# A change to a kernel

A Trainium2 kernel in raw Bass for eight cores. Each change is traced through the code before it is run; then its result is given, and at the end why.

## The inputs

From the reference program:

~~~python
D_MODEL = 1024
BATCH = 8
SEQ = 2048
DEPTH = 1
EPS = 1e-6
MLA_HEADS = 8
MLA_NOPE = 64
MLA_ROPE = 32
MLA_VDIM = 64
MLA_Q_RANK = 384
MLA_KV_RANK = 256
MLA_QK = MLA_NOPE + MLA_ROPE
MLA_WIDTH = MLA_HEADS * MLA_VDIM
ROPE_THETA = 10000.0
Q_BLOCK = 128
GLA_HEADS = 4
GLA_DK = D_MODEL // 2
GLA_DV = D_MODEL
GLA_HK = GLA_DK // GLA_HEADS
GLA_HV = GLA_DV // GLA_HEADS
GLA_GATE_RANK = 16
GLA_GATE_NORM = 16.0
GLA_CHUNK = 64
SPLITS = (MLA_Q_RANK, MLA_KV_RANK, MLA_ROPE, MLA_WIDTH,
          GLA_DK, GLA_DK, GLA_DV, GLA_GATE_RANK, GLA_DV,
          D_MODEL, D_MODEL)
D_IN = sum(SPLITS)
def setup_inputs(seed: int = 0) -> dict:
    key = jax.random.key(seed)
    ks = jax.random.split(key, 20)
    def w(k, shape, fan_in):
        return jax.random.normal(k, shape, jnp.float32) * fan_in ** -0.5
    def gain(k, shape):
        return 1.0 + 0.02 * jax.random.normal(k, shape, jnp.float32)
    x = jax.random.normal(ks[0], (BATCH, SEQ, D_MODEL), jnp.float32)
    positions = (jnp.arange(SEQ, dtype=jnp.int32)[None, :]
                 + jax.random.randint(ks[1], (BATCH, 1), 0, 64, dtype=jnp.int32))
    return {
        'x': x,
        'positions': positions,
        'g_in': gain(ks[2], (DEPTH, D_MODEL)),
        'w_in': w(ks[3], (DEPTH, D_MODEL, D_IN), D_MODEL),
        'g_q': gain(ks[4], (DEPTH, MLA_Q_RANK)),
        'w_uq': w(ks[5], (DEPTH, MLA_Q_RANK, MLA_HEADS * MLA_QK), MLA_Q_RANK),
        'g_kv': gain(ks[6], (DEPTH, MLA_KV_RANK)),
        'w_ukv': w(ks[7], (DEPTH, MLA_KV_RANK, MLA_HEADS * (MLA_NOPE + MLA_VDIM)), MLA_KV_RANK),
        'w_gla_gate': w(ks[8], (DEPTH, GLA_GATE_RANK, GLA_DK), GLA_GATE_RANK),
        'b_gla_gate': 0.01 * jax.random.normal(ks[9], (DEPTH, GLA_DK), jnp.float32),
        'g_gla': gain(ks[10], (DEPTH, GLA_HV)),
        'w_proj_mla': w(ks[11], (DEPTH, MLA_WIDTH, D_MODEL), MLA_WIDTH),
        'w_proj_gla': w(ks[12], (DEPTH, GLA_DV, D_MODEL), GLA_DV),
        'w_out': w(ks[13], (DEPTH, D_MODEL, D_MODEL), D_MODEL),
        'g_final': gain(ks[14], (D_MODEL,)),
    }
~~~

## The kernel

This version passes the check below. Parts that the changes do not touch are left out, as marked.

~~~python
import math
import numpy as np
import concourse.bass as bass
import concourse.mybir as mybir
from concourse.bass_utils import run_bass_kernel_spmd
F32 = mybir.dt.float32
BF16 = mybir.dt.bfloat16
I32 = mybir.dt.int32
AF = mybir.ActivationFunctionType
ALU = mybir.AluOpType
DSZ = {F32: 4, BF16: 2, I32: 4}
S = 2048
D = 1024
NT = 16
NC4 = 4
EPS = 1e-6
DIN = 6320
C_CQ, C_CKV, C_KR, C_ZM, C_QG, C_KG, C_VG, C_ALR, C_ZG, C_GM, C_GG = (
    0, 384, 640, 672, 1184, 1696, 2208, 3232, 3248, 4272, 5296)
NXB = 4
NPT = 3
UNITS = 40
SCALE = 96.0 ** -0.5
TWO_PI = 2 * math.pi
C1 = 6.28125
C2 = TWO_PI - C1
class Arena:
    def __init__(self, nc, nbytes):
        self.t = nc.alloc_sbuf_tensor("arena", [128, nbytes // 4], F32)
        self.nbytes = nbytes
        self.top = 0
        self.views = {F32: self.t}
    def at(self, off, dtype, n):
        sz = DSZ[dtype]
        assert off % 4 == 0 and off + n * sz <= self.nbytes, ("SBUF arena overflow", off, n * sz, self.nbytes)
        if dtype not in self.views:
            self.views[dtype] = self.t.bitcast(dtype)
        return self.views[dtype][:, off // sz: off // sz + n]
    def tile(self, dtype, n, align=64):
        off = (self.top + align - 1) // align * align
        self.top = off + n * DSZ[dtype]
        return self.at(off, dtype, n)
class Banks:
    def __init__(self, nc):
        self.full = [nc.alloc_semaphore(f"bank{b}_full") for b in range(8)]
        self.drained = [nc.alloc_semaphore(f"bank{b}_drained") for b in range(8)]
        self.n_full = [0] * 8
        self.n_drained = [0] * 8
        self.of = {}
    def take(self, key, b, drains=1, fills=1):
        before = self.n_drained[b]
        self.n_full[b] += fills
        self.n_drained[b] += drains
        self.of[key] = (b, self.n_full[b], before, self.n_drained[b])
class Engine:
    def __init__(self, e):
        self.e = e
        self.seen = {}
    def wait_ge(self, sem, value):
        if value > self.seen.get(sem.name, 0):
            self.seen[sem.name] = value
            self.e.wait_ge(sem, value)
BLOCKS = ("qg", "kg", "vg0", "vg1", "zg0", "zg1", "zm", "wpm", "gm0", "gm1", "pg0", "gg0", "pg1", "gg1", "wo0", "wo1")
def r3(ap, a):
    return ap.rearrange("p (a b) -> p a b", a=a)
def k3(dram2d):
    return dram2d.rearrange("(kc p) n -> p kc n", p=128)
PIECES = {"lat": 8, "sm": 8, "X1": 3, "X2": 3, "q": 3, "k": 2, "v": 4, "qg": 8, "kg": 8}
def group(key):
    n = PIECES[key[0]]
    return [("F", key, k) for k in range(n)]
def order_front():
    def lat(c, j, k0, k1):
        return group(("lat", c, j))[k0:k1]
    def tensor(s):
        c, i = s // 4 - 1, s % 4
        if c < 0:
            return {1: [("rtr", 0, 0), ("rtr", 0, 1)], 2: [("rtr", 1, 0), ("rtr", 1, 1), ("rtr", 2, 0), ("rtr", 2, 1)],
                    3: [("rtr", 3, 0), ("rtr", 3, 1)]}.get(s, [])
        if c > 3:
            return [("ones", 3, 3), ("ones", 3, 4)] + group(("v", 0, 1))
        if i == 0:
            return group(("sm", c)) + ([("ones", c - 1, 3), ("ones", c - 1, 4)] if c else []) + lat(c, 0, 0, 4)
        first = {9: ("q", 0, 0), 10: ("X1", 0), 11: ("X2", 0), 13: ("k", 0, 0), 14: ("v", 0, 0), 15: ("X1", 1),
                 17: ("q", 0, 1), 18: ("X2", 1), 19: ("k", 0, 1)}
        mine = group(first[s]) if s in first else []
        if i == 1:
            return lat(c, 0, 4, 8) + lat(c, 1, 0, 4) + mine + lat(c, 1, 4, 8)
        if i == 2:
            return lat(c, 2, 0, 6) + mine + [("ones", c, 0)] + lat(c, 2, 6, 8) + lat(c, 3, 0, 4) + [("ones", c, 1)]
        return lat(c, 3, 4, 8) + mine + [("ones", c, 2)] + lat(c, 4, 0, 8)
    def scalar(s):
        c, i = s // 4 - 1, s % 4
        out = {9: [("ev", ("q", 0, 0))], 15: [("ev", ("v", 0, 0))], 17: [("ev", ("q", 0, 1))], 20: [("ev", ("v", 0, 1))]}.get(s, [])
        if i == 0:
            return ([("sq", c - 1, 3), ("sq", c - 1, 4)] if c > 0 else []) + ([("norm", 3, 4)] if c > 3 else []) + out
        if i == 1:
            return ([("norm", c - 1, 4)] if c > 0 else []) + ([("sq", c, 0)] if c >= 0 else []) + out
        if c < 0:
            return out
        if i == 2:
            return [("alr", c), ("sq", c, 1)] + out
        return [("sq", c, 2)] + out + [("norm", c, 2)]
    def vector(s):
        c, i = s // 4 - 1, s % 4
        out = {10: [("ropeA", 0)], 11: [("ropeB", 0)], 12: [("ropeC", 0)], 14: [("ev", ("k", 0, 0))], 15: [("ropeA", 1)],
               18: [("ropeB", 1)], 19: [("ropeC", 1)], 20: [("ev", ("k", 0, 1))]}.get(s, [])
        if i == 0:
            return ([("nlat", c - 1, 2)] if c > 0 else []) + out + ([("nlat", 3, 4)] if c > 3 else [])
        if i == 1:
            return ([("kr", c)] if c >= 0 else []) + ([("nlat", c - 1, 4)] if c > 0 else []) + out
        if c < 0:
            return out
        return ([("krope", c)] if i == 2 else []) + out
    out = [("xs", 0), ("xn", 0), ("xs", 1), ("xn", 1), ("xt", 0), ("sin", 0), ("xs", 2)]
    for s in range(NT + 5):
        pe = tensor(s)
        if s + 1 < NT:
            pe = pe[0:6] + [("xt", s + 1)] + pe[6:]
        x2 = [("xn", s + 2)] if s + 2 < NT else []
        x3 = [("xs", s + 3)] if s + 3 < NT else []
        act = ([("xc", s)] if s < NT else []) + ([("sin", 1)] if s == 0 else [])
        if s >= 4 and s % 4 == 3:
            act += scalar(s)[:-1] + x3 + scalar(s)[-1:]
        else:
            act += scalar(s) + x3
        dve = vector(s)
        out += pe + act + dve[0:1] + x2 + dve[1:]
        if s < 4:
            out += [("rtc",) + g[1:] for g in pe if g[0] == "rtr"]
    return out
def attention_units():
    return [(p, c, hh, k) for p in range(4) for c in range(NC4) for hh in range(2) for k in range(2 * c + 2)]
N_QKG = (5, 7, 8, 12)
def order_attention():
    units = attention_units()
    qkg = [(w, l, c) for c in range(NC4) for l in range(4) for w in ("qg", "kg")]
    out = []
    fill, done, cost, total = [], 0, 0.0, 1.0
    def weight(u):
        p, c, hh, k = units[u]
        return 0.6 + 0.6 if k == 2 * c + 1 else 1.0
    ends = [v for v, (p, c, hh, k) in enumerate(units) if k == 2 * c + 1]
    for u in range(len(units) + 5):
# ... lines 145 to 172 left out
def order_gates():
    chains = [(c, l) for c in range(NC4) for l in range(4)]
    out = []
    for i in range(2 * NT):
        out.append(("vg", i // 2, i % 2))
        if i % 2 == 0:
            j = i // 2
            out += [("gate",) + chains[j], ("gexp",) + chains[j], ("gln",) + chains[j], ("scan",) + chains[j]]
            if j > 0:
                out += [("gexps",) + chains[j - 1], ("gmul",) + chains[j - 1]]
    out += [("gexps",) + chains[-1], ("gmul",) + chains[-1]]
    return out
# ... lines 185 to 205 left out
def order_merge():
    return [(which, m, c) for which in ("ym", "yg") for m in range(8) for c in range(NC4)]
def build_program():
    nc = bass.Bass("TRN2", target_bir_lowering=False)
    def din(name, shape, dt=F32):
        return nc.dram_tensor(name, shape, dt, kind="ExternalInput").ap()
# ... lines 212 to 226 left out
    out_d = nc.dram_tensor("out", [S, D], F32, kind="ExternalOutput").ap()
    A = Arena(nc, 212736)
    psum = nc.alloc_psum_tensor("psum", [128, 4096], F32)
    psum_b = psum.bitcast(BF16)
    B = Banks(nc)
    def bank(i):
        return psum[:, i * 512:(i + 1) * 512]
    def bank2(i):
        return r3(psum[:, i * 512:(i + 2) * 512], 2)
    def bank_b(i):
        return psum_b[:, i * 1024:(i + 1) * 1024]
    hT = r3(A.tile(BF16, 8 * S), 8)
    slots = [A.tile(BF16, 4096) for _ in range(4)]
    off_oT = (A.top + 63) // 64 * 64
    oT = r3(A.tile(BF16, 4 * S), 4)
    junk = A.tile(BF16, D)
    ident_b = A.tile(BF16, 128)
    ident_f = A.tile(F32, 128)
    ones_b = A.tile(BF16, 128)
    maskb = A.tile(BF16, 128)
    mask01 = A.tile(BF16, 128)
    eps_t = A.tile(F32, 1)
    half_t = A.tile(F32, 1)
    mhalf = A.tile(F32, 2)
    lnq_t = A.tile(F32, 1)
    sign_t = A.tile(F32, 1)
    gq_t = A.tile(F32, 3)
    gkv_t = A.tile(F32, 2)
    ggl_t = A.tile(F32, 2)
    nbg_t = A.tile(F32, 4)
    dec = r3(A.tile(F32, 4 * NT), 4)
    posi = A.tile(I32, NT)
    posf = A.tile(F32, NT)
    freqrow = A.tile(F32, 16)
    st0 = A.tile(F32, 3 * NT)
    ss4 = [A.tile(F32, 6) for _ in range(2)]
# ... lines 263 to 265 left out
    o_cq, o_ckv, o_QR, o_wuq, o_wukv, o_qg, o_kg, o_end = 55296, 67584, 75776, 83968, 88576, 92672, 109056, 125440
    assert base + o_end <= A.nbytes, (base + o_end, A.nbytes)
    def at(off, dtype, n):
        return A.at(base + off, dtype, n)
# ... lines 270 to 272 left out
    V = [r3(at(o_V + 6144 * i, BF16, NT * 192), NT) for i in range(2)]
    PT = [r3(at(o_PT + 2048 * i, BF16, 1024), 2) for i in range(NPT)]
# ... lines 275 to 278 left out
    QR = [at(o_QR + 4096 * i, BF16, S) for i in range(2)]
    wuq = r3(at(o_wuq, BF16, 3 * 768), 3)
    wukv = r3(at(o_wukv, BF16, 2 * 1024), 2)
    qgT = r3(at(o_qg, BF16, 4 * S), 4)
    kgT = r3(at(o_kg, BF16, 4 * S), 4)
    cosT = A.at(off_oT, F32, S)
    sinT = A.at(off_oT + 8192, F32, S)
    rep = [at(o_Q + 8192, F32, S), at(o_K + 8192, F32, S)]
    ang = [at(o_QR + 2048 * i, F32, 512) for i in range(4)]
    ang_i = [at(o_QR + 2048 * i, I32, 512) for i in range(4)]
    sq = [at(o_V + 6144 + 1024 * i, BF16, 512) for i in range(4)]
    rtmp = [at(o_V + 10240 + 2048 * i, F32, 512) for i in range(4)]
    krope = at(o_rc, BF16, S)
    krt = [slots[i].bitcast(F32)[:, 1536:2048] for i in range(2)]
    xs = [at(o_qg + 4096 * i, F32, D) for i in range(NXB)]
    xn = [at(o_kg + 2048 * i, BF16, D) for i in range(2)]
    gin_bc = at(o_kg + 4096, F32, D)
    ropet = [at(o_kg + 8192 + 2048 * i, F32, 512) for i in range(4)]
    gA = [at(o_K + 2048 * i, F32, 512) for i in range(2)]
    gB = [at(o_K + 4096 + 2048 * i, F32, 512) for i in range(2)]
    gC = [at(o_K + 8192 + 2048 * i, F32, 512) for i in range(2)]
    rmask = at(o_K + 12288, F32, 512)
    kstt = [r3(at(o_K + 14336 + 512 * i, BF16, 256), 2) for i in range(2)]
    junk2 = [at(o_K + 15360 + 512 * i, BF16, 256) for i in range(2)]
    zu = [at(o_K + 1024 * i, BF16, 512) for i in range(3)]
    vg = r3(at(o_cq, BF16, NT * 1024), NT)
    Sbf = [[r3(at(o_wukv + 2048 * p + 1024 * i, BF16, 512), 2) for i in range(2)] for p in range(2)]
    zgT = r3(at(0, BF16, 8 * S), 8)
    Sst = [r3(at(32768 + 2048 * p, F32, 512), 2) for p in range(2)]
    AmT = [r3(at(36864 + 512 * i, BF16, 256), 2) for i in range(2)]
    kstT = [r3(at(37888 + 512 * i, BF16, 256), 2) for i in range(2)]
# ... lines 310 to 316 left out
    gfin_bc = at(o_cq + 24576, F32, D)
    slots.append(at(o_cq + 28672, BF16, 4096))
    fst = st0
    UN = attention_units()
    FRONT, ATTN, GATES, GLA, MERGE = order_front(), order_attention(), order_gates(), order_gla(), order_merge()
    NU = len(UN)
    ENDS = [u for u, (p, c, hh, k) in enumerate(UN) if k == 2 * c + 1]
    def unit_n0(u):
        p, c, hh, k = UN[u]
        return 256 if k == 2 * c + 1 else 0
    def block_of(u):
        p, c, hh, k = UN[u]
        return (p * NC4 + c) * 2 + hh
    def block_ends(u):
        p, c, hh, k = UN[u]
        return k == 2 * c + 1
    n_misc = 0
    IN_FRONT = [st[1] for st in FRONT if st[0] == "F" and st[2] == 0]
    for st in FRONT + ATTN:
        if st[0] == "xt":
            B.take(st, 2)
        elif st[0] == "rtr":
            B.take(st, n_misc % 2)
            n_misc += 1
        elif st[0] == "ones" and st[2] in (0, 3):
            B.take(("norm",) + (st[1], (2, 4)[st[2] // 3]), 0)
        elif st[0] == "F" and st[2] == 0:
            if st[1][0] == "lat":
                B.take(st[1], 3 + st[1][2])
            elif st[1][0] == "sm":
                B.take(st[1], 1, drains=2)
            elif st[1] in IN_FRONT:
                B.take(st[1], 0 if st[1] in (("q", 0, 0), ("q", 0, 1), ("k", 0, 0)) else 1)
            else:
                B.take(st[1], n_misc % 2)
                n_misc += 1
        elif st[0] == "S":
            B.take(st, 2 + 2 * (st[1] % 2))
        elif st[0] == "PV" and block_ends(st[1]):
            n = block_of(st[1])
            B.take(("O", n), 6 + n % 2, fills=0)
    evac = {}
    for st in GATES:
# ... lines 360 to 365 left out
    for st in GLA:
        if st[0] in ("zg", "zm"):
# ... lines 368 to 379 left out
    for n, st in enumerate(MERGE):
# ... lines 381 to 385 left out
    sem = nc.alloc_semaphore
# ... lines 387 to 391 left out
    W = {}
    def load(name, slot, after, kcn=8):
        n_loads[slot] += 1
        i = BLOCKS.index(name)
        W[name] = (slot, n_loads[slot], r3(slots[slot], kcn), slots[slot], wblk_d[i * 128:(i + 1) * 128, :], after)
    load("qg", 2, None)
    load("kg", 3, None)
    load("vg0", 0, ("lat", 3, 2))
    load("vg1", 1, ("sm", 3))
    load("zg0", 2, ("qg", 3, 3))
    load("zg1", 3, ("kg", 3, 3))
    load("zm", 0, ("vg", NT - 1, 0))
    load("wpm", 1, ("vg", NT - 1, 1), 4)
    load("gm0", 2, ("zg", 3, 3))
    load("gm1", 3, ("zg", 7, 3))
    load("pg0", 4, None)
    load("gg0", 0, ("zm", 3, 3))
    load("pg1", 1, ("y", "ym", 7, 3))
    load("gg1", 2, ("g", "ym", 3, 3))
    wcq = [r3(slots[0][:, 1024 * j:1024 * (j + 1)], 8) for j in range(3)]
    wckv = r3(slots[1][:, 0:2048], 8)
    wsm = r3(slots[1][:, 2048:3072], 8)
    g_const, v_const, g_vones, g_gcon = sem("g_const"), sem("v_const"), sem("g_vones"), sem("g_gcon")
    d_xs = [sem(f"d_xs{i}") for i in range(NXB)]
    d_gin, d_pos, d_small = sem("d_gin"), sem("d_pos"), sem("d_small")
    a_xss, g_xms, g_xrs, v_xn = sem("a_xss"), sem("g_xms"), sem("g_xrs"), sem("v_xn")
    v_ang, a_sin = sem("v_ang"), sem("a_sin")
    a_sq, p_ones, a_lln, a_lrs = sem("a_sq"), sem("p_ones"), sem("a_lln"), sem("a_lrs")
    v_w = sem("v_w")
    v_kr1, v_kr, v_qr = sem("v_kr1"), sem("v_kr"), sem("v_qr")
    d_k0 = [sem(f"d_k0_{c}") for c in range(NC4)]
    d_q0 = [sem(f"d_q0_{c}") for c in range(NC4)]
    d_k1 = sem("d_k1")
    d_q = [None] + [sem(f"d_q{p}") for p in range(1, 4)]
    p_pv, a_rln, a_rc = sem("p_pv"), sem("a_rln"), sem("a_rc")
    d_wga, d_gla = sem("d_wga"), sem("d_gla")
    a_gexp, a_gln, v_scan, a_dec, a_gB, a_gC = (
        sem("a_gexp"), sem("a_gln"), sem("v_scan"), sem("a_dec"), sem("a_gB"), sem("a_gC"))
    v_qmul, v_kmul = sem("v_qmul"), sem("v_kmul")
    v_kst, a_sbf, a_oss, g_oms, g_ors = sem("v_kst"), sem("a_sbf"), sem("a_oss"), sem("g_oms"), sem("g_ors")
    v_zm, g_wg, v_yu, v_mT = sem("v_zm"), sem("g_wg"), sem("v_yu"), sem("v_mT")
    d_gfin = sem("d_gfin")
    d_wout = [sem("d_wout0"), sem("d_wout1")]
    d_xf = [sem(f"d_xf{i}") for i in range(NXB)]
    a_fss, a_fln, a_frs, v_oo = sem("a_fss"), sem("a_fln"), sem("a_frs"), sem("v_oo")
    d_out = [sem("d_out0"), sem("d_out1")]
    def full(key):
        b, n, _, _ = B.of[key]
        return B.full[b], n
    def drained(key):
        b, _, _, after = B.of[key]
        return B.drained[b], after
    def read_once(key):
        b, _, before, _ = B.of[key]
        return B.drained[b], before + 1
    LAST_O = [("O", 30), ("O", 31)]
    LAST_OT = ("ot", 2 * NT - 1)
    def sp_program(engine):
        e = Engine(engine)
        def load_x(t):
            engine.dma_start(out=xs[t % NXB], in_=x_d[t * 128:(t + 1) * 128, :]).then_inc(d_xs[t % NXB], 16)
        engine.dma_start(out=posi, in_=pos_d).then_inc(d_pos, 16)
        load_x(0)
        engine.dma_start(out=gin_bc, in_=gin_d.to_broadcast([128, D])).then_inc(d_gin, 16)
        for t in range(1, NXB):
            load_x(t)
        engine.dma_start(out=gq_t, in_=gq_d).then_inc(d_small, 16)
        engine.dma_start(out=gkv_t, in_=gkv_d).then_inc(d_small, 16)
        for t in range(NXB, NT):
            e.wait_ge(v_xn, t - NXB + 1)
            load_x(t)
        for c in range(NC4):
            sl = slice(c * 512, (c + 1) * 512)
            e.wait_ge(v_kr, c + 1)
            for hf in range(2):
                engine.dma_start(out=Kall[64 + 16 * hf:80 + 16 * hf, 0:2, sl], in_=krope[32 * hf:32 * hf + 16, sl].unsqueeze(1).to_broadcast([16, 2, 512])).then_inc(d_k0[c], 16)
            if c < 2:
                e.wait_ge(v_qr, 2 * c + 2)
                for h in range(2):
                    for hf in range(2):
                        engine.dma_start(out=Qall[64 + 16 * hf:80 + 16 * hf, h, sl], in_=QR[hf][16 * h:16 * h + 16, sl]).then_inc(d_q0[c], 16)
        e.wait_ge(*full(("rtr", 3, 0)))
        e.wait_ge(*full(("rtr", 3, 1)))
        for hf in range(2):
            engine.dma_start(out=Kall[64 + 16 * hf:80 + 16 * hf, 2:4, :], in_=krope[32 * hf:32 * hf + 16, :].unsqueeze(1).to_broadcast([16, 2, S])).then_inc(d_k1, 16)
        for c in range(2, NC4):
# ... lines 478 to 483 left out
        engine.dma_start(out=wga[16:32, :], in_=wgg_d).then_inc(d_wga, 16)
        engine.dma_start(out=nbg_t, in_=bgg_d).then_inc(d_gla, 16)
        engine.dma_start(out=ggl_t, in_=ggla_d).then_inc(d_gla, 16)
# ... lines 487 to 493 left out
        engine.dma_start(out=gfin_bc, in_=gfin_d.to_broadcast([128, D])).then_inc(d_gfin, 16)
        for t in range(NXB):
            engine.dma_start(out=xf[t], in_=x_d[t * 128:(t + 1) * 128, :]).then_inc(d_xf[t], 16)
        for t in range(NT):
# ... lines 498 to 505 left out
            if u < NT:
                engine.dma_start(out=xf[u % NXB], in_=x_d[u * 128:(u + 1) * 128, :]).then_inc(d_xf[u % NXB], 16)
        for k in range(2):
            e.wait_ge(d_out[k], 16 * (NT // 2 + k))
    def pool_program(engine):
        e = Engine(engine)
        TT = engine.tensor_tensor
        def load_slot(name):
            slot, _, _, dst, src, after = W[name]
            if after is not None:
                e.wait_ge(*full(after))
            engine.dma_start(out=dst, in_=src).then_inc(d_slot[slot], 16)
        engine.iota(iota_i, [[1, 128]], base=0, channel_multiplier=-1).then_inc(g_const, 1)
# ... lines 519 to 523 left out
        engine.memset(mhalf, -0.5).then_inc(g_const, 1)
        engine.memset(lnq_t, math.log(128.0 ** -0.5)).then_inc(g_const, 1)
        engine.memset(sign_t, 1.0).then_inc(g_const, 1)
        e.wait_ge(g_const, 22)
        engine.memset(sign_t[0:16, :], -1.0).then_inc(g_const, 1)
        engine.memset(V[0][:, :, 64:128], 1.0).then_inc(g_vones, 1)
        for st in FRONT:
            if st == ("xs", 2):
                engine.dma_start(out=slots[1][:, 2048:3072], in_=wsm_d).then_inc(d_sm, 16)
                for j in range(3):
                    engine.dma_start(out=slots[0][:, 1024 * j:1024 * (j + 1)], in_=wcq_d[:, 1024 * j:1024 * (j + 1)]).then_inc(d_cq[j], 16)
                engine.dma_start(out=slots[1][:, 0:2048], in_=wckv_d).then_inc(d_ckv, 16)
            elif st == ("xs", 6):
                engine.dma_start(out=wuq, in_=r3(wuq_d, 3)).then_inc(d_wuq, 16)
                engine.dma_start(out=wukv, in_=r3(wukv_d, 2)).then_inc(d_wukv, 16)
            elif st == ("xs", 14):
                load_slot("qg")
                load_slot("kg")
            if st[0] == "xs":
                t = st[1]
                ss, ms, rs = (st0[:, 3 * t + k:3 * t + k + 1] for k in range(3))
                e.wait_ge(a_xss, t + 1)
                engine.tensor_scalar(out=ms, in0=ss, scalar1=1.0 / D, scalar2=EPS, op0=ALU.mult, op1=ALU.add).then_inc(g_xms, 1)
                e.wait_ge(g_xms, t + 1)
                TT(out=rs, in0=ms, in1=mhalf[:, 0:1], op=ALU.pow).then_inc(g_xrs, 1)
        e.wait_ge(v_kr, 4)
        e.wait_ge(*full(("norm", 3, 4)))
        for j in range(5):
            e.wait_ge(*drained(("lat", 3, j)))
        engine.memset(V[1][:, :, 64:128], 1.0).then_inc(g_vones, 1)
        load_slot("vg0")
        load_slot("vg1")
        e.wait_ge(*full(("rtr", 3, 0)))
        e.wait_ge(*full(("rtr", 3, 1)))
        e.wait_ge(g_vones, 2)
        engine.memset(wga, 0.0).then_inc(g_gcon, 1)
        e.wait_ge(g_gcon, 1)
        e.wait_ge(d_gla, 32)
        engine.tensor_scalar(out=nbg_t, in0=nbg_t, scalar1=-1.0, scalar2=None, op0=ALU.mult).then_inc(g_gcon, 1)
        load_slot("zg0")
        load_slot("zg1")
        e.wait_ge(p_pv, NU)
        engine.memset(rmask, 1.0).then_inc(g_gcon, 1)
# ... lines 567 to 582 left out
        def gains(name):
            slot, n, w = W[name][0:3]
            e.wait_ge(d_slot[slot], 16 * n)
            for par in range(2):
                half = w.rearrange("p (k two) n -> p k two n", two=2)[:, :, par, :]
                engine.tensor_scalar(out=half, in0=half, scalar1=ggl_t[:, par:par + 1], scalar2=None, op0=ALU.mult).then_inc(g_wg, 1)
        gains("pg0")
        e.wait_ge(v_zm, 16)
        for hf in range(2):
            i = BLOCKS.index(("wo0", "wo1")[hf])
            engine.dma_start(out=woutb[:, hf, :], in_=wblk_d[i * 128:(i + 1) * 128, :]).then_inc(d_wout[hf], 16)
        load_slot("gg1")
        load_slot("pg1")
        gains("pg1")
    def pe_program(engine):
        e = Engine(engine)
        def bank_free(key):
            b, _, before, _ = B.of[key]
            e.wait_ge(B.drained[b], before)
            return b
        def evacuated(key):
            e.wait_ge(*drained(key))
        def weights(name):
            slot, n, w = W[name][0:3]
            e.wait_ge(d_slot[slot], 16 * n)
            return w
        def last_of(key, mm):
            mm.then_inc(full(key)[0], 1)
        def hT_ready(c):
            for t in range(4 * c, 4 * c + 4):
                evacuated(("xt", t))
        def piece(key, k):
            kind = key[0]
            if kind in ("lat", "sm"):
                c = key[1]
                sl = slice(c * 512, (c + 1) * 512)
                if kind == "sm":
                    e.wait_ge(d_sm, 16)
                    w = wsm[:, k, :]
                elif key[2] < 3:
                    e.wait_ge(d_cq[key[2]], 16)
                    w = wcq[key[2]][:, k, :]
                else:
                    e.wait_ge(d_ckv, 16)
                    w = wckv[:, k, (key[2] - 3) * 128:(key[2] - 2) * 128]
                hT_ready(c)
                b = bank_free(key)
                mm = engine.matmul(bank(b), lhsT=w, rhs=hT[:, k, sl], start=(k == 0), stop=(k == 7))
            elif kind in ("X1", "X2"):
                c = key[1]
                c0 = 512 if kind == "X1" else 640
                e.wait_ge(v_w, 3)
                for j in range(3):
                    evacuated(("lat", c, j))
                b = bank_free(key)
                mm = engine.matmul(bank(b), lhsT=wuq[:, k, c0:c0 + 128], rhs=cqT[:, k, c * 512:(c + 1) * 512], start=(k == 0), stop=(k == 2))
            elif kind == "q":
                _, p, c = key
                e.wait_ge(v_w, 3)
                for j in range(3):
                    evacuated(("lat", c, j))
                b = bank_free(key)
                mm = engine.matmul(bank(b), lhsT=wuq[:, k, p * 128:(p + 1) * 128], rhs=cqT[:, k, c * 512:(c + 1) * 512], start=(k == 0), stop=(k == 2))
            elif kind == "k":
                _, p, c = key
                e.wait_ge(v_w, 5)
                for j in range(3, 5):
                    evacuated(("lat", c, j))
                b = bank_free(key)
                mm = engine.matmul(bank(b), lhsT=wukv[:, k, p * 128:(p + 1) * 128], rhs=ckvT[:, k, c * 512:(c + 1) * 512], start=(k == 0), stop=(k == 1))
            elif kind == "v":
                _, p, c = key
                e.wait_ge(v_w, 5)
                for j in range(3, 5):
                    evacuated(("lat", c, j))
                b = bank_free(key)
                t = 4 * c + k
                for kc in range(2):
                    mm = engine.matmul(bank(b)[:, k * 128:(k + 1) * 128], lhsT=ckvT[:, kc, t * 128:(t + 1) * 128],
                                       rhs=wukv[:, kc, 512 + p * 128:640 + p * 128], start=(kc == 0), stop=(kc == 1))
            else:
                _, l, c = key
                w = weights(kind)
                b = bank_free(key)
                mm = engine.matmul(bank(b), lhsT=w[:, k, l * 128:(l + 1) * 128], rhs=hT[:, k, c * 512:(c + 1) * 512], start=(k == 0), stop=(k == 7))
            if k == PIECES[kind] - 1:
                last_of(key, mm)
        n_ones = 0
        for st in FRONT:
            if st[0] == "rtr":
                _, g, idx = st
                e.wait_ge(v_const, 2)
                e.wait_ge(a_sin, 2 * (g // 2) + idx + 1)
                b = bank_free(st)
                for k in range(4):
                    t = 4 * g + k
                    mm = engine.transpose(out=bank(b)[:, k * 128:(k + 1) * 128], in_=rep[idx][:, t * 128:(t + 1) * 128], identity=ident_f)
                last_of(st, mm)
            elif st[0] == "xt":
                t = st[1]
                e.wait_ge(v_xn, t + 1)
                b = bank_free(st)
                for kc in range(8):
                    mm = engine.transpose(out=bank_b(b)[:, kc * 128:(kc + 1) * 128], in_=xn[t % 2][:, kc * 128:(kc + 1) * 128], identity=ident_b)
                last_of(st, mm)
            elif st[0] == "F":
                piece(st[1], st[2])
            elif st[0] == "ones":
                _, c, j = st
                fin = ("norm", c, 2 if j < 3 else 4)
                b = B.of[fin][0]
                e.wait_ge(g_const, 23)
                e.wait_ge(a_sq, 5 * c + j + 1)
                if j in (0, 3):
                    bank_free(fin)
                mm = engine.matmul(bank(b), lhsT=ones_b, rhs=sq[n_ones % 4], start=(j in (0, 3)), stop=(j in (2, 4)))
                n_ones += 1
                mm.then_inc(B.full[b] if j in (2, 4) else p_ones, 1)
        for st in ATTN:
# ... lines 702 to 745 left out
        for st in GATES:
# ... lines 747 to 759 left out
        for st in GLA:
# ... lines 761 to 813 left out
        for st in MERGE:
# ... lines 815 to 843 left out
    def act_program(engine):
        e = Engine(engine)
        def filled(key):
            e.wait_ge(*full(key))
            return B.of[key][0]
        def evacuated(key):
            e.wait_ge(*drained(key))
        e.wait_ge(v_const, 4)
        e.wait_ge(g_const, 23)
        n_sq = 0
        for st in FRONT:
            if st[0] == "xs":
                t = st[1]
                e.wait_ge(d_xs[t % NXB], 16 * (t // NXB + 1))
                e.wait_ge(a_xss, t)
                engine.activation(out=junk, in_=xs[t % NXB], func=AF.Square, accum_out=st0[:, 3 * t:3 * t + 1]).then_inc(a_xss, 1)
            elif st[0] == "sin":
                e.wait_ge(v_ang, 11)
                half = st[1]
                for idx in range(2):
                    src = r3(ang[1][:, idx * 256 + half * 128:idx * 256 + half * 128 + 128], 8).unsqueeze(2).to_broadcast([128, 8, 8, 16])
                    dst = rep[idx][:, half * 1024:(half + 1) * 1024].rearrange("p (t h f) -> p t h f", t=8, h=8)
                    engine.activation(out=dst, in_=src, func=AF.Sin).then_inc(a_sin, 1)
            elif st[0] == "xc":
                t = st[1]
                b = filled(("xt", t))
                engine.activation(out=hT[:, :, t * 128:(t + 1) * 128], in_=r3(bank_b(b), 8), func=AF.Copy).then_inc(B.drained[b], 1)
            elif st[0] == "sq":
                _, c, j = st
                b = filled(("lat", c, j))
                if n_sq >= 4:
                    cc, jj = divmod(n_sq - 4, 5)
                    if jj in (2, 4):
                        e.wait_ge(*full(("norm", cc, jj)))
                    else:
                        e.wait_ge(p_ones, 3 * cc + (0, 1, 1, 2, 2)[jj] + 1)
                engine.activation(out=sq[n_sq % 4], in_=bank(b), func=AF.Square).then_inc(a_sq, 1)
                n_sq += 1
            elif st[0] == "norm":
                _, c, j = st
                b = filled(st)
                i = 0 if j == 2 else 2
                engine.activation(out=rtmp[i], in_=bank(b), func=AF.Ln, scale=1.0 / (384.0 if j == 2 else 256.0), bias=eps_t).then_inc(B.drained[b], 1)
                evacuated(st)
                if c > 0:
                    for jj in range(3) if j == 2 else range(3, 5):
                        evacuated(("lat", c - 1, jj))
                engine.activation(out=rtmp[i + 1], in_=rtmp[i], func=AF.Exp, scale=-0.5).then_inc(a_lrs, 1)
            elif st[0] == "alr":
                c = st[1]
                b = filled(("sm", c))
                e.wait_ge(*read_once(("sm", c)))
                engine.activation(out=alr[:, c * 512:(c + 1) * 512], in_=bank(b)[0:32, :], func=AF.Copy).then_inc(B.drained[b], 1)
            elif st[0] == "ev" and st[1][0] == "q":
                _, p, c = st[1]
# ... lines 899 to 903 left out
            elif st[0] == "ev" and st[1][0] == "v":
# ... lines 905 to 907 left out
                dst = V[0][:, 4 * c:4 * c + 4, :].rearrange("p t (s e) -> p t s e", s=3)[:, :, 0:3:2, :]
                engine.activation(out=dst, in_=bank(b).rearrange("p (t s e) -> p t s e", t=4, s=2), func=AF.Copy).then_inc(B.drained[b], 1)
        for st in ATTN:
            if st[0] == "S":
# ... lines 912 to 916 left out
                elif u == 0:
                    for j in range(5):
                        evacuated(("lat", 3, j))
                engine.activation(out=PT[u % NPT][:, :, n0:512], in_=bank2(b)[:, :, n0:512], func=AF.Exp, scale=SCALE).then_inc(B.drained[b], 1)
            elif st[0] == "rcp":
                n_o = st[1]
# ... lines 923 to 932 left out
                e.wait_ge(p_pv, u + 1)
                engine.activation(out=rc[k][slo:slo + 64, :], in_=bank(b)[slo:slo + 64, :], func=AF.Ln).then_inc(a_rln, 1)
                e.wait_ge(a_rln, n_o + 1)
                engine.activation(out=rc[k][slo:slo + 64, :], in_=rc[k][slo:slo + 64, :], func=AF.Exp, scale=-1.0).then_inc(a_rc, 1)
        e.wait_ge(p_pv, NU)
        e.wait_ge(g_gcon, 2)
        for st in GATES:
            if st[0] == "vg" and evac[st] == "act":
                _, t, hp = st
                b = filled(st)
                engine.activation(out=vg[:, t, hp * 512:(hp + 1) * 512], in_=bank(b), func=AF.Copy).then_inc(B.drained[b], 1)
            elif st[0] == "gexp":
                _, c, l = st
                j = 4 * c + l
                b = filled(("gate", c, l))
                if j >= 2:
                    e.wait_ge(a_gC, j - 1)
                engine.activation(out=gA[j % 2], in_=bank(b), func=AF.Exp, scale=-1.0, bias=nbg_t[:, l:l + 1]).then_inc(B.drained[b], 1)
            elif st[0] == "gln":
                _, c, l = st
                j = 4 * c + l
                evacuated(("gate", c, l))
                if j >= 2:
                    e.wait_ge(v_qmul, j - 1)
                engine.activation(out=gB[j % 2], in_=gA[j % 2], func=AF.Ln, bias=1.0, scale=1.0).then_inc(a_gln, 1)
            elif st[0] == "gexps":
                _, c, l = st
                j = 4 * c + l
                e.wait_ge(v_scan, j + 1)
                engine.activation(out=dec[:, l, 4 * c:4 * c + 4], in_=r3(gA[j % 2], 4)[:, :, 127], func=AF.Exp, scale=-1.0 / 16).then_inc(a_dec, 1)
                engine.activation(out=gB[j % 2], in_=gA[j % 2], func=AF.Exp, scale=-1.0 / 16, bias=lnq_t).then_inc(a_gB, 1)
                if j >= 2:
                    e.wait_ge(v_kmul, j - 1)
                engine.activation(out=gC[j % 2], in_=gA[j % 2], func=AF.Exp, scale=1.0 / 16).then_inc(a_gC, 1)
        n_zm = 0
        for st in GLA:
            if st[0] == "zg":
                _, m, c = st
                b = filled(st)
                engine.activation(out=zgT[:, m, c * 512:(c + 1) * 512], in_=bank(b), func=AF.Silu).then_inc(B.drained[b], 1)
            elif st[0] == "zm":
                b = filled(st)
                if n_zm >= 3:
                    e.wait_ge(v_zm, n_zm - 2)
                engine.activation(out=zu[n_zm % 3], in_=bank(b), func=AF.Silu).then_inc(B.drained[b], 1)
                n_zm += 1
            elif st[0] == "st0":
                u = st[1]
                if u // 2 < NT - 1:
                    b = filled(("kt", u))
                    if u >= 2:
                        filled(("ps", u - 2))
                    engine.activation(out=kstt[u % 2], in_=r3(bank_b(b)[:, 0:256], 2), func=AF.Copy).then_inc(B.drained[b], 1)
            elif st[0] == "st1":
                u = st[1]
                t, p = divmod(u, 2)
                if t < NT - 1:
                    evacuated(("ps", u))
                    if t >= 1:
                        filled(("o", u - 2))
                    engine.activation(out=Sbf[p][(t + 1) % 2].rearrange("p l v -> p (l v)"), in_=Sst[p].rearrange("p l v -> p (l v)"), func=AF.Copy).then_inc(a_sbf, 1)
                b = filled(("o", u))
                if u >= 2:
                    evacuated(("o", u - 2))
                for l in range(2):
                    if u >= 1:
                        e.wait_ge(a_oss, 2 * (u - 1) + l + 1)
                    engine.activation(out=junk2[l], in_=bank(b)[:, l * 256:(l + 1) * 256], func=AF.Square, accum_out=ss4[u % 2][:, l:l + 1]).then_inc(a_oss, 1)
        evacuated(LAST_OT)
        for n, st in enumerate(MERGE):
            b = filled(("g",) + st)
            engine.activation(out=yt[n % 2], in_=bank(b), func=AF.Tanh, scale=0.5).then_inc(B.drained[b], 1)
        for t in range(NT):
            ss, ln, rs = (fst[:, 3 * t + k:3 * t + k + 1] for k in range(3))
            evacuated(("f", t, 0))
            eps = eps_t
            if t == NT - 1:
                engine.activation(out=junk[:, 0:512], in_=xf[t % NXB][:, 0:512], func=AF.Square, accum_out=ss).then_inc(a_fss, 1)
                e.wait_ge(a_fss, t + 1)
                eps = half_t
                engine.activation(out=eps, in_=ss, func=AF.Identity, scale=1.0 / D, bias=eps_t).then_inc(a_fln, 1)
                evacuated(("f", t, 1))
                e.wait_ge(a_fln, t + 1)
                engine.activation(out=junk[:, 512:1024], in_=xf[t % NXB][:, 512:1024], func=AF.Square, accum_out=ss).then_inc(a_fss, 1)
            else:
                evacuated(("f", t, 1))
                engine.activation(out=junk, in_=xf[t % NXB], func=AF.Square, accum_out=ss).then_inc(a_fss, 1)
            last = t // (NT - 1)
            e.wait_ge(a_fss, t + 1 + last)
            engine.activation(out=ln, in_=ss, func=AF.Ln, scale=1.0 / D, bias=eps).then_inc(a_fln, 1)
            e.wait_ge(a_fln, t + 1 + last)
            engine.activation(out=rs, in_=ln, func=AF.Exp, scale=-0.5).then_inc(a_frs, 1)
    def dve_program(engine):
        e = Engine(engine)
        def filled(key):
            e.wait_ge(*full(key))
            return B.of[key][0]
        def evacuated(key):
            e.wait_ge(*drained(key))
        TT, TS, STT, CP = engine.tensor_tensor, engine.tensor_scalar, engine.scalar_tensor_tensor, engine.tensor_copy
        e.wait_ge(g_const, 1)
        TS(out=ident_f, in0=iota_i, scalar1=0, scalar2=None, op0=ALU.is_equal).then_inc(v_const, 1)
        e.wait_ge(v_const, 1)
        CP(out=ident_b, in_=ident_f).then_inc(v_const, 1)
        TS(out=maskb, in0=iota_i, scalar1=0, scalar2=-30000.0, op0=ALU.is_lt, op1=ALU.mult).then_inc(v_const, 1)
        TS(out=mask01, in0=iota_i, scalar1=0, scalar2=None, op0=ALU.is_ge).then_inc(v_const, 1)
# ... lines 1039 to 1049 left out
        e.wait_ge(v_ang, 5)
        STT(out=ang[1], in0=ang[3], scalar=-C1, in1=ang[0], op0=ALU.mult, op1=ALU.add).then_inc(v_ang, 1)
        e.wait_ge(v_ang, 6)
        STT(out=ang[0], in0=ang[3], scalar=-C2, in1=ang[1], op0=ALU.mult, op1=ALU.add).then_inc(v_ang, 1)
        e.wait_ge(v_ang, 7)
        TS(out=ang[2], in0=ang[0], scalar1=math.pi, scalar2=-TWO_PI, op0=ALU.is_gt, op1=ALU.mult)
# ... lines 1056 to 1062 left out
        def rope_first(c):
            sl = slice(c * 512, (c + 1) * 512)
            for idx in range(2):
                evacuated(("rtr", c, idx))
            if c > 0:
                e.wait_ge(v_qr, 2 * c)
            b = filled(("X1", c))
            TT(out=ropet[0], in0=bank(b), in1=cosT[:, sl], op=ALU.mult)
            TT(out=ropet[3], in0=bank(b), in1=sinT[:, sl], op=ALU.mult).then_inc(B.drained[b], 1)
        def rope_second(c):
            sl = slice(c * 512, (c + 1) * 512)
            b = filled(("X2", c))
            TT(out=ropet[1], in0=bank(b), in1=sinT[:, sl], op=ALU.mult)
            TT(out=ropet[2], in0=bank(b), in1=cosT[:, sl], op=ALU.mult).then_inc(B.drained[b], 1)
        def rope_sums(c):
            sl = slice(c * 512, (c + 1) * 512)
            evacuated(("X1", c))
            evacuated(("X2", c))
            TT(out=QR[0][:, sl], in0=ropet[0], in1=ropet[1], op=ALU.subtract).then_inc(v_qr, 1)
            TT(out=QR[1][:, sl], in0=ropet[2], in1=ropet[3], op=ALU.add).then_inc(v_qr, 1)
        def piece_done(key):
# ... lines 1084 to 1098 left out
            elif kind == "v":
# ... lines 1100 to 1105 left out
                CP(out=dst, in_=bank(b).rearrange("p (t s e) -> p t s e", t=4, s=2)).then_inc(B.drained[b], 1)
            elif kind in ("qg", "kg"):
                _, l, c = key
                b = filled(key)
                dst = qgT if kind == "qg" else kgT
                CP(out=dst[:, l, c * 512:(c + 1) * 512], in_=bank(b)).then_inc(B.drained[b], 1)
        for st in FRONT:
            if st[0] == "rtc":
                _, g, idx = st
                b = filled(("rtr", g, idx))
                CP(out=(sinT, cosT)[idx][:, g * 512:(g + 1) * 512], in_=bank(b)).then_inc(B.drained[b], 1)
            elif st[0] == "xn":
                t = st[1]
                rs = st0[:, 3 * t + 2:3 * t + 3]
                e.wait_ge(d_gin, 16)
                e.wait_ge(g_xrs, t + 1)
                if t >= 2:
                    filled(("xt", t - 2))
                STT(out=xn[t % 2], in0=xs[t % NXB], scalar=rs, in1=gin_bc, op0=ALU.mult, op1=ALU.mult).then_inc(v_xn, 1)
            elif st[0] == "nlat":
                _, c, j = st
                e.wait_ge(a_lrs, 2 * c + (1 if j == 2 else 2))
                for jj in range(3) if j == 2 else range(3, 5):
                    dst = (cqT[:, jj, :] if jj < 3 else ckvT[:, jj - 3, :])[:, c * 512:(c + 1) * 512]
                    b = filled(("lat", c, jj))
                    TT(out=dst, in0=bank(b), in1=rtmp[1 if j == 2 else 3], op=ALU.mult).then_inc(B.drained[b], 1)
                if (c, j) == (0, 2):
                    e.wait_ge(d_small, 32)
                    e.wait_ge(d_wuq, 16)
                    for k in range(3):
                        TS(out=wuq[:, k, :], in0=wuq[:, k, :], scalar1=gq_t[:, k:k + 1], scalar2=None, op0=ALU.mult).then_inc(v_w, 1)
                    e.wait_ge(d_wukv, 16)
                    for k in range(2):
                        TS(out=wukv[:, k, :], in0=wukv[:, k, :], scalar1=gkv_t[:, k:k + 1], scalar2=None, op0=ALU.mult).then_inc(v_w, 1)
# ... lines 1140 to 1149 left out
            elif st[0] == "krope":
                c = st[1]
                e.wait_ge(v_kr1, c + 1)
                e.wait_ge(*read_once(("sm", c)))
                STT(out=krope[0:48, c * 512:(c + 1) * 512], in0=krt[1][0:48, :], scalar=sign_t[0:48, :], in1=krt[0][0:48, :], op0=ALU.mult, op1=ALU.add).then_inc(v_kr, 1)
            elif st[0] == "ropeA":
                rope_first(st[1])
# ... lines 1157 to 1162 left out
        for st in ATTN:
# ... lines 1164 to 1173 left out
        for st in GATES:
# ... lines 1175 to 1194 left out
        for st in GLA:
# ... lines 1196 to 1238 left out
            elif st[0] == "st2b":
# ... lines 1240 to 1245 left out
                zsl = zgT[:, 4 * p:4 * p + 4, tb]
                TT(out=zsl, in0=r3(bank_b(b)[:, 0:512], 4), in1=zsl, op=ALU.mult).then_inc(B.drained[b], 1)
        for n, st in enumerate(MERGE):
            which, m, c = st
# ... lines 1250 to 1252 left out
            if which == "ym":
                STT(out=mT[:, m, sl], in0=yt[n % 2], scalar=1.0, in1=bank(b), op0=ALU.add, op1=ALU.mult).then_inc(B.drained[b], 1)
            else:
                STT(out=yu[n % 2], in0=yt[n % 2], scalar=1.0, in1=bank(b), op0=ALU.add, op1=ALU.mult).then_inc(B.drained[b], 1)
                evacuated(("y",) + st)
                evacuated(("y", "ym", m, c))
                TT(out=mT[:, m, sl], in0=mT[:, m, sl], in1=yu[n % 2], op=ALU.add).then_inc(v_mT, 1)
        e.wait_ge(d_gfin, 16)
        for t in range(NT + 1):
            if t < NT:
                e.wait_ge(d_xf[t % NXB], 16 * (t // NXB + 1))
                for hf in range(2):
                    b = filled(("f", t, hf))
                    xh = xf[t % NXB][:, hf * 512:(hf + 1) * 512]
                    STT(out=xh, in0=bank(b), scalar=0.5, in1=xh, op0=ALU.mult, op1=ALU.add).then_inc(B.drained[b], 1)
            if t >= 1:
                u = t - 1
# ... lines 1270 to 1272 left out
                for cols in ([slice(0, D)] if u < NT - 1 else [slice(0, 512), slice(512, D)]):
                    STT(out=oout[u % 2][:, cols], in0=xf[u % NXB][:, cols], scalar=fst[:, 3 * u + 2:3 * u + 3], in1=gfin_bc[:, cols], op0=ALU.mult, op1=ALU.mult).then_inc(v_oo, 1)
    with nc.Block() as block:
        block.tensor(pe_program)
# ... lines 1277 to 1281 left out
_NC_CACHE = {}
# ... lines 1283 to 1298 left out
    def rows(w):
        k, n = w.shape
        return np.ascontiguousarray(w.reshape(k // 128, 128, n).transpose(1, 0, 2).reshape(128, k // 128 * n))
# ... lines 1302 to 1329 left out
~~~

## The check

Each version is built for the chip and then run in the instruction-level simulator with its race detector on. The run must end, and the outputs must be finite and agree with the reference within bounds. A version can fail by a data race, a semaphore race, a deadlock, NaN or inf, wrong values, a read of memory that it has not written, or a refusal by the build. The simulator fills memory that was never written with NaN and refuses most reads of bytes that still belong to an earlier tile.

## Change 1, to the kernel above

~~~diff
--- before.py
+++ after.py
@@ -112,21 +112,18 @@
         if c < 0:
             return out
         return ([("krope", c)] if i == 2 else []) + out
-    out = [("xs", 0), ("xn", 0), ("xs", 1), ("xn", 1), ("xt", 0), ("sin", 0), ("xs", 2)]
-    for s in range(NT + 5):
-        pe = tensor(s)
-        if s + 1 < NT:
-            pe = pe[0:6] + [("xt", s + 1)] + pe[6:]
+    out = [("xs", 0), ("xn", 0), ("xs", 1), ("xn", 1), ("sin", 0), ("xs", 2)]
+    for s in range(NT + 4):
+        pe = tensor(s + 1)
         x2 = [("xn", s + 2)] if s + 2 < NT else []
         x3 = [("xs", s + 3)] if s + 3 < NT else []
-        act = ([("xc", s)] if s < NT else []) + ([("sin", 1)] if s == 0 else [])
-        if s >= 4 and s % 4 == 3:
-            act += scalar(s)[:-1] + x3 + scalar(s)[-1:]
+        act, dve = scalar(s + 1), vector(s + 1)
+        if act and act[-1][0] == "norm" and act[-1][2] == 2:
+            act = act[:-1] + x3 + act[-1:]
         else:
-            act += scalar(s) + x3
-        dve = vector(s)
+            act = ([("sin", 1)] if s == 0 else []) + act + x3
         out += pe + act + dve[0:1] + x2 + dve[1:]
-        if s < 4:
+        if s < 3:
             out += [("rtc",) + g[1:] for g in pe if g[0] == "rtr"]
     return out
 def attention_units():
@@ -291,7 +288,7 @@
     krope = at(o_rc, BF16, S)
     krt = [slots[i].bitcast(F32)[:, 1536:2048] for i in range(2)]
     xs = [at(o_qg + 4096 * i, F32, D) for i in range(NXB)]
-    xn = [at(o_kg + 2048 * i, BF16, D) for i in range(2)]
+    xn = [slots[2][:, D * i:D * (i + 1)] for i in range(NXB)]
     gin_bc = at(o_kg + 4096, F32, D)
     ropet = [at(o_kg + 8192 + 2048 * i, F32, 512) for i in range(4)]
     gA = [at(o_K + 2048 * i, F32, 512) for i in range(2)]
@@ -333,9 +330,7 @@
     n_misc = 0
     IN_FRONT = [st[1] for st in FRONT if st[0] == "F" and st[2] == 0]
     for st in FRONT + ATTN:
-        if st[0] == "xt":
-            B.take(st, 2)
-        elif st[0] == "rtr":
+        if st[0] == "rtr":
             B.take(st, n_misc % 2)
             n_misc += 1
         elif st[0] == "ones" and st[2] in (0, 3):
@@ -414,6 +409,7 @@
     g_const, v_const, g_vones, g_gcon = sem("g_const"), sem("v_const"), sem("g_vones"), sem("g_gcon")
     d_xs = [sem(f"d_xs{i}") for i in range(NXB)]
     d_gin, d_pos, d_small = sem("d_gin"), sem("d_pos"), sem("d_small")
+    d_hT = [sem(f"d_hT{i}") for i in range(NXB)]
     a_xss, g_xms, g_xrs, v_xn = sem("a_xss"), sem("g_xms"), sem("g_xrs"), sem("v_xn")
     v_ang, a_sin = sem("v_ang"), sem("a_sin")
     a_sq, p_ones, a_lln, a_lrs = sem("a_sq"), sem("p_ones"), sem("a_lln"), sem("a_lrs")
@@ -457,9 +453,11 @@
             load_x(t)
         engine.dma_start(out=gq_t, in_=gq_d).then_inc(d_small, 16)
         engine.dma_start(out=gkv_t, in_=gkv_d).then_inc(d_small, 16)
-        for t in range(NXB, NT):
-            e.wait_ge(v_xn, t - NXB + 1)
-            load_x(t)
+        for t in range(NT):
+            e.wait_ge(v_xn, t + 1)
+            engine.dma_start(out=hT[:, :, t * 128:(t + 1) * 128], in_=xn[t % NXB], transpose=True).then_inc(d_hT[t % NXB], 16)
+            if t + NXB < NT:
+                load_x(t + NXB)
         for c in range(NC4):
             sl = slice(c * 512, (c + 1) * 512)
             e.wait_ge(v_kr, c + 1)
@@ -536,9 +534,6 @@
             elif st == ("xs", 6):
                 engine.dma_start(out=wuq, in_=r3(wuq_d, 3)).then_inc(d_wuq, 16)
                 engine.dma_start(out=wukv, in_=r3(wukv_d, 2)).then_inc(d_wukv, 16)
-            elif st == ("xs", 14):
-                load_slot("qg")
-                load_slot("kg")
             if st[0] == "xs":
                 t = st[1]
                 ss, ms, rs = (st0[:, 3 * t + k:3 * t + k + 1] for k in range(3))
@@ -546,6 +541,10 @@
                 engine.tensor_scalar(out=ms, in0=ss, scalar1=1.0 / D, scalar2=EPS, op0=ALU.mult, op1=ALU.add).then_inc(g_xms, 1)
                 e.wait_ge(g_xms, t + 1)
                 TT(out=rs, in0=ms, in1=mhalf[:, 0:1], op=ALU.pow).then_inc(g_xrs, 1)
+        load_slot("kg")
+        for i in range(NXB):
+            e.wait_ge(d_hT[i], 16 * (NT // NXB))
+        load_slot("qg")
         e.wait_ge(v_kr, 4)
         e.wait_ge(*full(("norm", 3, 4)))
         for j in range(5):
@@ -609,8 +608,8 @@
         def last_of(key, mm):
             mm.then_inc(full(key)[0], 1)
         def hT_ready(c):
-            for t in range(4 * c, 4 * c + 4):
-                evacuated(("xt", t))
+            for i in range(NXB):
+                e.wait_ge(d_hT[i], 16 * (c + 1))
         def piece(key, k):
             kind = key[0]
             if kind in ("lat", "sm"):
@@ -677,13 +676,6 @@
                 for k in range(4):
                     t = 4 * g + k
                     mm = engine.transpose(out=bank(b)[:, k * 128:(k + 1) * 128], in_=rep[idx][:, t * 128:(t + 1) * 128], identity=ident_f)
-                last_of(st, mm)
-            elif st[0] == "xt":
-                t = st[1]
-                e.wait_ge(v_xn, t + 1)
-                b = bank_free(st)
-                for kc in range(8):
-                    mm = engine.transpose(out=bank_b(b)[:, kc * 128:(kc + 1) * 128], in_=xn[t % 2][:, kc * 128:(kc + 1) * 128], identity=ident_b)
                 last_of(st, mm)
             elif st[0] == "F":
                 piece(st[1], st[2])
@@ -864,10 +856,6 @@
                     src = r3(ang[1][:, idx * 256 + half * 128:idx * 256 + half * 128 + 128], 8).unsqueeze(2).to_broadcast([128, 8, 8, 16])
                     dst = rep[idx][:, half * 1024:(half + 1) * 1024].rearrange("p (t h f) -> p t h f", t=8, h=8)
                     engine.activation(out=dst, in_=src, func=AF.Sin).then_inc(a_sin, 1)
-            elif st[0] == "xc":
-                t = st[1]
-                b = filled(("xt", t))
-                engine.activation(out=hT[:, :, t * 128:(t + 1) * 128], in_=r3(bank_b(b), 8), func=AF.Copy).then_inc(B.drained[b], 1)
             elif st[0] == "sq":
                 _, c, j = st
                 b = filled(("lat", c, j))
@@ -1119,9 +1107,9 @@
                 rs = st0[:, 3 * t + 2:3 * t + 3]
                 e.wait_ge(d_gin, 16)
                 e.wait_ge(g_xrs, t + 1)
-                if t >= 2:
-                    filled(("xt", t - 2))
-                STT(out=xn[t % 2], in0=xs[t % NXB], scalar=rs, in1=gin_bc, op0=ALU.mult, op1=ALU.mult).then_inc(v_xn, 1)
+                if t >= NXB:
+                    e.wait_ge(d_hT[t % NXB], 16 * (t // NXB))
+                STT(out=xn[t % NXB], in0=xs[t % NXB], scalar=rs, in1=gin_bc, op0=ALU.mult, op1=ALU.mult).then_inc(v_xn, 1)
             elif st[0] == "nlat":
                 _, c, j = st
                 e.wait_ge(a_lrs, 2 * c + (1 if j == 2 else 2))
~~~

### Trace

1. The diff in order.
- `order_front`: drops the `xt` and `xc` steps, runs `range(NT + 4)` on `tensor/scalar/vector(s + 1)`, and emits `rtc` for `s < 3`.
- `xn`: moves from two tiles at `o_kg` to four tiles in `slots[2]`.
- Bank takes: the `xt` take of bank 2 goes.
- `d_hT`: four new semaphores.
- SP: per tile, waits `v_xn`, transposes `xn` into `hT` by DMA, then reloads `xs`.
- Pool: `qg` and `kg` load after the FRONT loop, `qg` behind `d_hT`.
- PE: `hT_ready` waits `d_hT`; the `xt` transposes go.
- ACT: the `xc` copies go.
- DVE: `xn` waits `d_hT` in place of `filled(("xt", t - 2))`.

2. Is any step lost by the shift? Old s ran 0..20; new s runs 0..19 and asks for 1..20. At index 0, c = -1 and i = 0: `tensor(0)` is `{...}.get(0, [])`, and `scalar(0)` and `vector(0)` are empty, so nothing is lost. `rtr` steps come from `tensor(1..3)`, that is new s = 0..2, which `s < 3` covers with their `rtc`. `xn(s+2)` reaches 15 at s = 13 and `xs(s+3)` reaches 15 at s = 12. The prelude supplies xn 0, 1 and xs 0, 1, 2. Each step occurs once.

3. Does the norm test pick the same steps as `s % 4 == 3`? `scalar` at i = 3 and c >= 0 ends in `("norm", c, 2)`, including index 15, where `ev v` sits before the norm. `scalar(16)` ends in `sq`; `scalar(20)` has `norm 3 4` but ends in `ev`, and j is 4 there. The selected set is the same. `sin 1` is placed at s = 0 in the else branch, where `scalar(1)` is empty.

4. Can the new order deadlock? Chunk c's `lat` and `sm` need tiles up to 4c+3.
- First trip, c = 0: PE `tensor(4)` waits each `d_hT[i]` >= 16. On DVE, xn 3 sits at s = 1, ahead of `vector(5)` work. ACT has xs 3 at s = 0, ahead of any `sq`.
- Middle trip, c = 2: tiles 8..11. DVE reaches xn 11 at s = 9, after `vector(10)[0]`, which is `krope 1` and belongs to chunk 1. ACT reaches xs 11 at s = 8, after `scalar(9)`: `norm 0 4`, `sq 1 0` and the `q` evacuation. All of these need only chunks 0 and 1.
- Last, xn 15 at s = 13 follows `vector(14)[0]`, which is `krope 2` and needs chunk 2 data, ready from tiles up to 11. xs 15 on ACT at s = 12 follows `scalar(13)`, containing `sq 2 0`, also tiles up to 11.
No tile waits for a product of its own chunk.

5. Can SP block the chain? Its loop waits only `v_xn >= t + 1`, issues the transpose, then `load_x(t + 4)`. DVE xn t waits `d_hT[t % 4] >= 16 * (t // 4)`: for t = 4, 16 on `d_hT[0]`, from tile 0; for t = 15, 48 on `d_hT[3]`, from tiles 3, 7 and 11. SP issued those earlier. The K and Q rotary DMAs now start after `v_xn` reaches 16 rather than 12. Does printed front work need `d_k0` or `d_q0`? No printed FRONT branch waits on them; the consumers lie in ATTN lines left out. DVE can finish xn 15 without them.

6. Could a `d_hT` wait be met by mixed increments? The Trainium skill's DMA page warns that two DMAs in flight on one semaphore can satisfy a wait early. Tile t+4 shares `d_hT[t % 4]` with tile t, but its transpose waits for xn t+4, which itself waited for tile t's full 16. Only one is ever in flight per semaphore. PE then waits 16, 32, 48 and 64, exact full counts.

7. Is `slots[2]` free? Four tiles of 1024 bf16 fill its 4096 elements exactly. `wcq` lies in slot 0, `wckv` and `wsm` in slot 1, `krt` in slots 0 and 1 at elements 3072..4095. The next writer of slot 2 is `load_slot("qg")`, after all four `d_hT` reach 64, so every transpose has read its tile. `kg` goes into slot 3, which no earlier printed access uses. Later `zg0` in slot 2 still waits `full(("qg", 3, 3))`. Whether left-out lines put another view there is not shown.

8. Is the xs reuse safe? `load_x(t+4)` follows `v_xn >= t+1`. xn t came after `g_xrs`, which came after `a_xss`, so both readers of that buffer have finished. `d_xs` has one load in flight per slot.

9. Is the DMA transpose legal? It is issued by SP (HWDGE), of bf16, with 128 partitions, into SBUF. `hT[:, :, t*128:...]` has 256-byte runs at 256-byte offsets. The wanted map is `hT[p, kc, m] = xn[m, kc*128 + p]`, equal to the old eight PE transposes; the [128, 8, 128] destination holds the 1024 transposed rows as 8 blocks of 128. How the builder treats a 3-D destination is not shown; element counts agree. The skill's DMA page warns that transposes on two descriptor streams corrupt each other: every printed transposing DMA is on SP, one stream, so the case does not arise in printed code.

10. Which orderings went with the removed waits?
- `xt` full told DVE that PE had read `xn`; `d_hT` now says so for the DMA.
- `xt` drained told PE that ACT had progressed; PE's other reads of ACT data have their own waits, `a_sin` for `rep` and `a_sq` for `sq`.
- ACT's sin reads of `ang`, later overlaid by `QR`, still reach DVE through `rtr` full, as PE waited `a_sin` first.

11. Do bank counts stay consistent? `xt` was bank 2's only front use. Both fills and drains are counted by `B.take`, so `S` units on bank 2 start from 0. The `rtr` rotation over banks 0 and 1 keeps its order since `n_misc` never counted `xt`. ATTN lines on bank 3 are left out, but their front predecessors `lat` are unchanged.

12. Does later `hT` reading stay ordered? `qg` and `kg` pieces have no `hT_ready`, but PE ran `sm` and `lat` for c = 3 first, waiting 64 on every `d_hT`. PE is the consumer in each printed case.

13. Weighing: no fault follows from the printed lines. The riskiest new access is the DMA write of `hT` from `slots[2]`, closed by `e.wait_ge(d_hT[i], 16 * (c + 1))` for readers and by the 64-count wait ahead of `load_slot("qg")` for the buffer. The remaining doubt is the builder's handling of the 3-D transpose destination. The forecast is a pass.

Verdict before the run: it passes the check (chance of passing: 75 in 100).

### Result

The version passed the check. It also gave the right result on a Trainium2 chip.

## Why change 1 passed

A near version failed with a data race:

~~~text
RaceCondition: Single-core race (core 0)
WRITE(arena) without proper synchronization with prior op READ(arena) that updates d_hT0 to 16, but this WRITE only waited on d_hT0 >= 0. The prior op is SDMA packets on HWDGE queue of SP (qSPDynamicHW) engines 0,1,2,3,4,5,6,7,8,9,10,11,12,13,14,15 (#8 on engine 0).
Prior Instruction I-8175 :  SP DmaTransposeAnt out=[dt.bfloat16@arena_set:[[106368, 128], [2048, 8], [1, 128]]] in=[dt.bfloat16@arena_set+24576:[[106368, 128], [1, 1024]]] tile_src_rows=16 tile_src_cols=128  update:S[d_hT0]+=16
[cut]
~~~

From that version to this one:

~~~diff
--- before.py
+++ after.py
@@ -1110,5 +1110,5 @@
                 if t >= NXB:
                     e.wait_ge(d_hT[t % NXB], 16 * (t // NXB))
-                STT(out=xn[t % 2], in0=xs[t % NXB], scalar=rs, in1=gin_bc, op0=ALU.mult, op1=ALU.mult).then_inc(v_xn, 1)
+                STT(out=xn[t % NXB], in0=xs[t % NXB], scalar=rs, in1=gin_bc, op0=ALU.mult, op1=ALU.mult).then_inc(v_xn, 1)
             elif st[0] == "nlat":
                 _, c, j = st
~~~

The easiest break is the reuse of the `xn` tiles, which an asynchronous DMA now reads. Four tiles lie in `slots[2]`. SP transposes from `xn[t % NXB]` and increments `d_hT[t % NXB]` by 16. DVE waits only `if t >= NXB`, for `e.wait_ge(d_hT[t % NXB], 16 * (t // NXB))`. That is enough only because the write has the same index, `out=xn[t % NXB]`: tiles 0 to 3 land in fresh storage, tile 4 waits for 16 on `d_hT[0]`, tile 15 for 48 on `d_hT[3]`.

The near version wrote `xn[t % 2]`. Tile 2 then overwrites the first tile with no `d_hT` wait, while SP's transpose of tile 0 may still read it. The message fits: the prior READ is a transpose with input at `arena_set+24576`, which is 16384 elements of `hT` plus two slots of 4096, the start of `slots[2]`. The WRITE "only waited on d_hT0 >= 0". The part of the message shown names no writer, but only this line differs between the two versions, and by the code DVE's `xn` for t = 2 is the one later write to that tile made before DVE has waited on `d_hT[0]` at all. By the code, SP would also have read `xn[2]` and `xn[3]`, which the near version never wrote as such (not run to that point).

The rule, from the code and the message: a rewrite by a compute engine needs the reader's DMA completion. The DMA page of the Trainium skill states that the full 16 means completion.

The trace in hindsight. Steps 5 and 6 decided it: they gave the exact counts of the `d_hT` wait and showed one transpose in flight per semaphore; step 10 said which wait replaced `filled(("xt", t - 2))`. Step 13 named `hT` readers and the `load_slot("qg")` wait as the closing lines; the near run shows the ring's index and wait were the tighter place. The doubt in steps 9 and 13 about the 3-D transpose destination is settled: the passing version built and ran right on the chip. The near message prints such an `out`, `[2048, 8], [1, 128]`. Steps 5, 7 and 11 noted left-out lines (ATTN consumers, other views of slot 2, bank 3); the pass shows no fault there.

To carry over. When a DMA becomes the reader of a rotating buffer, check that the writer's index, the reader's index, the semaphore index and the first trip that waits all use the same ring size.
